# A change to a kernel

A Trainium2 kernel in raw Bass. Each change is traced through the code before it is run; then its result is given, and at the end why.

## The inputs

From the reference program:

~~~python
D_MODEL = 1024
BATCH = 1
SEQ = 512
DEPTH = 1
HEAD_DIM = 64
A_Q_HEADS = 8
A_KV_HEADS = 2
A_WINDOW = 128
B_GROUPS = ((128, 1), (512, 4), (2048, 16))
B_HEADS_PER_GROUP = 8
A_WIDTH = A_Q_HEADS * HEAD_DIM
B_WIDTH = B_HEADS_PER_GROUP * HEAD_DIM
N_BRANCHES = 2
N_BUCKETS = 32
MAX_DISTANCE = 1024
REL_HEADS = A_Q_HEADS + len(B_GROUPS) * B_HEADS_PER_GROUP
PROJ_SIZES = (A_WIDTH, A_KV_HEADS * HEAD_DIM, A_KV_HEADS * HEAD_DIM,
              len(B_GROUPS) * B_WIDTH, len(B_GROUPS) * B_WIDTH, len(B_GROUPS) * B_WIDTH,
              A_WIDTH, B_WIDTH, N_BRANCHES * D_MODEL)
IN_WIDTH = sum(PROJ_SIZES)
EPS = 1e-6
NEG_INF = -1e30
DEPTH_2 = 2
D_MIX = D_MODEL
A_HEADS = 4
A_WIDTH_2 = A_HEADS * HEAD_DIM
A_CHUNK = 128
B_HEADS = 8
B_DK = 64
B_DV = 64
B_WIDTH_2 = B_HEADS * B_DV
B_CONV = 4
B_CHUNK = 64
C_HEADS = 4
C_DK = 32
C_DV = 64
C_KEY = C_HEADS * C_DK
C_WIDTH = C_HEADS * C_DV
C_RANK = 16
C_TAU = 16.0
C_CHUNK = 64
D_FF = 2816
EPS_2 = 1e-5
def setup_inputs(seed=0):
    out = dict(first_inputs(seed))
    for name, value in second_inputs(seed + 1).items():
        if name != "x":
            out[name + "_2"] = value
    return out
def setup_inputs(seed=0):
    import zlib
    import numpy as np
    out = dict(_drawn_inputs(seed))
    spreads = {}
    factors = {'norm_gain': 8.0,
     'q_norm_a': 8.0,
     'k_norm_a': 8.0,
     'q_norm_b': 8.0,
     'k_norm_b': 8.0,
     'sink_a': 8.0,
     'b_merge': 8.0,
     'sgu_ln_g_2': 8.0,
     'sgu_ln_b_2': 58.326,
     'sgu_b_2': 3.52,
     'gdn_norm_g_2': 2.719,
     'gla_gate_up_2': 3.661,
     'gla_gate_b_2': 8.0,
     'gla_norm_g_2': 5.053}
    for name, (base, spread) in spreads.items():
        noise = np.random.default_rng([zlib.crc32(name.encode()), seed]).standard_normal(out[name].shape)
        drawn = base * np.exp(spread * noise) if base else spread * noise
        out[name] = jnp.asarray(drawn.astype(out[name].dtype))
    for name, factor in factors.items():
        out[name] = (out[name] * factor).astype(out[name].dtype)
    return out
~~~

## The kernel

This version passes the check below. Parts that the changes do not touch are left out, as marked.

~~~python
from contextlib import ExitStack
import numpy as np
import concourse.bass as bass
from concourse import mybir
F32 = mybir.dt.float32
F32R = mybir.dt.float32r
ALU = mybir.AluOpType
ACT = mybir.ActivationFunctionType
AXX = mybir.AxisListType.X
P = 128
TOK = 512
D = 1024
KT = D // P
DFF = 2816
FT = DFF // P
LAYERS = 2
# ... lines 17 to 19 left out
CH = 64
NCH = TOK // CH
PAIRS = 4
UP = 2 * FT // 2
DOWN = 2 * KT
INP = 14
# ... lines 26 to 28 left out
OFF_IN = UP + DOWN
# ... lines 30 to 78 left out
    put("keep", np.tile((np.arange(TOK) % CH != 0)[None, :], (P, 1)))
# ... lines 80 to 90 left out
CONST_AT, CONSTS = const_columns()
NC = CONSTS.shape[1]
PK_LN, PK_CONV, PK_GN, PK_LAN, PK_ALOG, PK_DT, PK_GB, PK_UP = 0, 48, 96, 97, 98, 99, 100, 104
NPK = 232
SG_G, SG_B, SG_BS, SG_W = 0, 256, 512, 768
# ... lines 96 to 110 left out
def program(nc, stream, pk, sg, consts, consts2, rel, p1, x_in, out):
    base = BASE
    with ExitStack() as ctx:
        scr_t = nc.dram_tensor("bias_rows", (4, P, 8, 512), F32)
# ... lines 115 to 138 left out
        pkt = sb("pkt", 196 + NC * 4 / K1 + 0.03125, [P, NPK])
# ... lines 140 to 147 left out
        tmp = sb("tmp", 168, [P, 6, TOK])
        zs = sb("zs", 180, [P, PAIRS, TOK])
        rows = sb("rows", 188, [P, TOK])
        gam = sb("gam", 190, [P, TOK])
# ... lines 152 to 158 left out
        nega = sb("nega", 192.875, [P, 8])
        state = sb("state", 193, [P, 2, PAIRS, CH])
        unew = sb("unew", 195, [P, PAIRS, CH])
        au = sb("au", 144, [P, 2, TOK])
        av = sb("av", 148, [P, 4, 256])
        cqk = sb("cqk", 152, [P, 2, TOK])
        cr = sb("cr", 156, [P, 2, TOK])
        cv = sb("cv", 160, [P, 4, 256])
        sgp = sb("sgp", 136, [P, NSG])
        bcum = sb("bcum", 164, [P, TOK])
        la = sb("la", 166, [P, TOK])
# ... lines 170 to 173 left out
        stat = sb("stat", 132, [P, 4, 6])
        mv = sb("mv", 132.125, [P, 4, 2])
        sgt = sb("sgt", 132.25, [P, 4])
        gtA = sb("gtA", 132.5, [P, NCH])
        cols = sb("cols", 206.25, [P, 8])
        ps = nc.alloc_psum_tensor("ps", [P, 8, TOK], F32)
# ... lines 180 to 183 left out
        sgw = sgp[:, SG_W:SG_W + 512].rearrange("p (h i) -> p h i", i=P)
# ... lines 185 to 210 left out
        def C(name, *shape):
            a, w = CONST_AT[name]
            v = cst[:, a:a + w]
            return v
# ... lines 215 to 220 left out
        def chunks(v):
            return v.rearrange("p (c t) -> p c t", t=CH)
        landed = [sem("landed0"), sem("landed1")]
        evac = [sem("evac0"), sem("evac1")]
# ... lines 225 to 227 left out
        def n_evac(l, p, off):
            n = (min(off, OFF_DN1) + (max(off - OFF_IN, 0) if off <= OFF_DN2 else OFF_DN2 - OFF_IN)) // 2
            if p:
                n += max(min(off, OFF_IN) - OFF_DN1, 0) // 2 + max(off - OFF_DN2, 0) // 2
            return l * (E0_PER + p * 2 * KT) + BASE_E + n
        def c_no(l, off):
            return l * PER + base + off
        BASE_E = base // 2
        E0_PER = (OFF_DN1 + OFF_DN2 - OFF_IN) // 2
        N_CHUNKS = base + LAYERS * PER + 2
# ... lines 238 to 292 stand in the diff
                            t = 2 * q + k
                            sh = 3 - tap
                            if tap == 2:
# ... lines 296 to 298 left out
                            y = qkv[:, t, sh:TOK]
                            m += 1
                            c = PK_CONV + 4 * t + tap
# ... lines 302 to 333 stand in the diff
                nc.vector.scalar_tensor_tensor(out=tiles[t], in0=tiles[t], scalar=factors[t], in1=tmp[:, 4 + t % 2, :],
                                               op0=ALU.mult, op1=ALU.mult).then_inc(s["hn_d"], 1)
                if then:
                    dve.wait_ge(s["hn_d"], n + 1)
                    then(t)
        HN = 8 + 2 + 4 + 0
        def qk_tiles():
            return [qkv[:, t, :] for t in range(8)]
        def o_tiles():
            return [oT[:, pr, :] for pr in range(PAIRS)]
        def oA_tiles():
            return [oA[:, a, :] for a in range(2)]
# ... lines 346 to 362 stand in the diff
                    mm = te.matmul(ps[64 * (c % 2):64 * (c % 2) + 64, h, (c // 2) * CH:(c // 2 + 1) * CH],
                                   tmp[32 * h:32 * h + 32, 1, c * CH:(c + 1) * CH],
                                   cqk[32 * h:32 * h + 32, 0, c * CH:(c + 1) * CH], start=True, stop=True)
            mm.then_inc(s["ga_ps2"], 1)
            pe.wait_ge(s["ga_dve"], l * 16 + 7)
            for t in range(4):
                mm = te.transpose(ps[:, 5, t * P:(t + 1) * P], cqk[:, 1, t * P:(t + 1) * P], C("ident"))
            mm.then_inc(s["ga_ps2"], 1)
            pe.wait_ge(s["ga_act2"], l * 1 + 1)
            pe.wait_ge(s["sg_dve"], l * 16 + 16)
            pe.sem_inc(s["apart_pe"], 1)
            for c in range(NCH):
                b, t = 64 * (c % 2), c // 2
                for h in range(4):
                    mm = te.matmul(ps[32 * h:32 * h + 32, 6 + c % 2, t * CH:(t + 1) * CH], kdA[b:b + 64, t, 32 * h:32 * h + 32],
                                   cv[b:b + 64, t, 64 * h:64 * h + 64], start=True, stop=True)
            mm.then_inc(s["ga_ps2"], 1)
            pe.wait_ge(s["ga_dve"], l * 16 + 16)
# ... lines 381 to 388 left out
            pe.wait_ge(s["hn_std"], l * 14 + 10)
            pe.sem_inc(s["apart_pe"], 1)
# ... lines 391 to 463 left out
            pe.sem_inc(s["apart_pe"], 1)
            HEADS = [(pr, b) for pr in range(PAIRS) for b in (0, 64)]
            for c in range(NCH):
                st = state[:, c % 2]
                pe.wait_ge(s["rc_st"], l * 9 + c + 1)
                pe.sem_inc(s["apart_pe"], 1)
                for pr, b in HEADS:
                    mm = te.matmul(ps[b:b + 64, 0, pr * CH:(pr + 1) * CH], nwT[b:b + 64, pr, c, :], st[b:b + 64, pr, :], start=True, stop=True)
                mm.then_inc(s["rc_u"], 1)
                pe.wait_ge(s["rc_un"], l * 8 + c + 1)
                pe.sem_inc(s["apart_pe"], 1)
                for pr, b in HEADS:
                    mm = te.matmul(ps[b:b + 64, 3, pr * CH:(pr + 1) * CH], kN[b:b + 64, pr, c, :], unew[b:b + 64, pr, :], start=True, stop=True)
                mm.then_inc(s["rc_ds"], 1)
                if c >= 2:
                    pe.wait_ge(s["rc_ov"], l * 8 + c - 1)
                    pe.sem_inc(s["apart_pe"], 1)
                for pr, b in HEADS:
                    dst = ps[b:b + 64, 1 + c % 2, pr * CH:(pr + 1) * CH]
                    te.matmul(dst, st[b:b + 64, pr, :], qT[b:b + 64, pr, c * CH:(c + 1) * CH], start=True, stop=False)
                    mm = te.matmul(dst, unew[b:b + 64, pr, :], pT[b:b + 64, pr, c, :], start=False, stop=True)
                mm.then_inc(s["rc_o"], 1)
            heads_norm_pe(pe, 4, hn + 10)
# ... lines 487 to 514 stand in the diff
            for a in range(2):
                for b in range(2):
                    ac.activation(oA[:, a, :].rearrange("p (t b i) -> p b t i", b=2, i=CH)[:, b], ps[:, 2 * a + b, 0:256].rearrange("p (t i) -> p t i", i=CH),
                                  ACT.Copy).then_inc(s["ga_o"], 1)
            act.wait_ge(s["ga_o"], l * 4 + 4)
            heads_norm_act(act, oA_tiles(), hn + 8, 1.0, eps_col("eps2"))
            ac.activation(gam[0:8, :], rows[0:8, :], ACT.Sigmoid).then_inc(s["gt_act"], 1)
            mix_hi(l, act, ((0, au[:, 0, :], "mixA", 1), (1, au[:, 1, :], "mixA", 2), (6, cr[:, 0, :], "mixC", 1), (7, cr[:, 1, :], "mixC", 2)), 0)
            act.wait_ge(s["tok_ps"], l * 2 + 1)
            ac.activation(kN[:, :, :, :], ps[:, 0:4, :].rearrange("p a (c t) -> p a c t", t=CH), ACT.Copy).then_inc(s["tok_sb"], 1)
            for pr in range(PAIRS):
                b4, d0 = 4 * (pr % 2), l * 44 + pr * 11 + 1
                act.wait_ge(s["dp_dve"], d0 + 2)
                ac.activation(tmp[:, 1, :], ps[:, b4, :], ACT.Exp).then_inc(s["dp_act"], 1)
                act.wait_ge(s["dp_dve"], d0 + 3)
                ac.activation(tmp[:, 2, :], tmp[:, 2, :], ACT.Exp).then_inc(s["dp_act"], 1)
                act.wait_ge(s["dp_dve"], d0 + 4)
                ac.activation(tmp[:, 0, :], tmp[:, 0, :], ACT.Exp, scale=-1.0).then_inc(s["dp_act"], 1)
            act.wait_ge(s["dp_dve"], l * 44 + 45)
            ac.activation(gtot[:, :, :], glast[:, :, :], ACT.Exp).then_inc(s["kv_act"], 1)
            ac.activation(egN[:, :, :], gN[:, :, :], ACT.Exp).then_inc(s["kv_act"], 1)
            act.wait_ge(s["kv_dve"], l * 6 + 1)
            ac.activation(kdN[:, :, :], kdN[:, :, :], ACT.Exp).then_inc(s["kv_act"], 1)
            with act.Fori(0, 5) as lev:
                for pr in range(PAIRS):
                    act.wait_ge(s["lv_x"], l * 20 + lev * 4 + pr + 5)
                    act.wait_ge(s["lv_t"], l * 20 + lev * 4 + pr + 1)
                    ac.activation(Xb[:, pr, :, :], chunks(ps[:, pr, :]), ACT.Copy).then_inc(s["lv_act"], 1)
            act.wait_ge(s["wu_ps"], l * 2 + 1)
            ac.activation(nwT[:, :, :, :], ps[:, 0:4, :].rearrange("p a (c t) -> p a c t", t=CH), ACT.Copy, scale=-1.0).then_inc(s["wu_sb"], 1)
# ... lines 545 to 549 left out
            heads_norm_act(act, o_tiles(), hn + 10, 1.0, eps_col("eps2"))
# ... lines 551 to 555 left out
        def mix_rest(l, pool, tiles, n0):
            for m, (k, src) in enumerate(tiles):
                pool.wait_ge(s["mix_hi"], l * 8 + n0 + m + 1)
                nc.gpsimd.tensor_tensor(xl[:, k, :], src, xh[:, k, :].bitcast(F32), ALU.subtract).then_inc(s["mix_lo"], 1)
        def mixer_pool(l, pool):
            gp = nc.gpsimd
            pool.wait_ge(s["sgp_in"], l * 16 + 16)
            gp.tensor_tensor(sgw, sgw, C("upper128").unsqueeze(1).to_broadcast([P, 4, P]), ALU.mult).then_inc(s["sg_pool"], 1)
            pool.wait_ge(s["sg_dve"], l * 16 + 13)
            gp.tensor_tensor(av[:, :, :], av[:, :, :], sgp[:, SG_G:SG_G + 256].unsqueeze(1).to_broadcast([P, 4, 256]), ALU.mult).then_inc(s["sg_pool"], 1)
            pool.wait_ge(s["sg_pool"], l * 3 + 2)
            gp.tensor_tensor(av[:, :, :], av[:, :, :], sgp[:, SG_B:SG_B + 256].unsqueeze(1).to_broadcast([P, 4, 256]), ALU.add).then_inc(s["sg_pool"], 1)
            mix_rest(l, pool, ((0, au[:, 0, :]), (1, au[:, 1, :]), (6, cr[:, 0, :]), (7, cr[:, 1, :])), 0)
            for pr in range(PAIRS):
# ... lines 570 to 572 left out
                gp.tensor_tensor(pT[:, pr], pT[:, pr], bc(C("upper64")), ALU.mult).then_inc(s["dp_pool"], 1)
                pool.wait_ge(s["dp_act"], l * 12 + pr * 3 + 2)
                pool.wait_ge(s["dp_pool"], p0)
                gp.tensor_tensor(chunks(tmp[:, 3, :]), chunks(tmp[:, 2, :]), bc(C("strict64")), ALU.mult).then_inc(s["dp_pool"], 1)
                pool.wait_ge(s["dp_dve"], d0 + 8)
                gp.tensor_tensor(chunks(tmp[:, 5, :]), LT[:, pr], bc(C("upT1")), ALU.mult).then_inc(s["dp_pool"], 1)
                pool.wait_ge(s["dp_pool"], p0 + 3)
                gp.tensor_tensor(TT[:, pr], bc(C("eye64")), chunks(tmp[:, 5, :]), ALU.subtract).then_inc(s["dp_pool"], 1)
                pool.wait_ge(s["dp_dve"], d0 + 10)
                gp.tensor_tensor(chunks(tmp[:, 4, :]), chunks(tmp[:, 4, :]), bc(C("low1")), ALU.mult).then_inc(s["dp_pool"], 1)
                pool.wait_ge(s["dp_pool"], p0 + 5)
                gp.tensor_tensor(Tm[:, pr], bc(C("eye64")), chunks(tmp[:, 4, :]), ALU.subtract).then_inc(s["dp_pool"], 1)
            a0 = CONST_AT["upT2"][0]
            with pool.Fori(0, 5) as lev:
                for pr in range(PAIRS):
                    pool.wait_ge(s["lv_x"], l * 20 + lev * 4 + pr + 1)
                    pool.sem_inc(s["apart_pool"], 1)
                    gp.tensor_tensor(chunks(tmp[:, pr, :]), LT[:, pr], bc(cst[:, bass.ds(lev * 64 + a0, 64)]), ALU.mult).then_inc(s["lv_pool"], 1)
            mix_rest(l, pool, [(2 + pr, oT[:, pr, :]) for pr in range(PAIRS)], 4)
        def mixer_dve(l, dve):
# ... lines 593 to 644 stand in the diff
            dve.wait_ge(s["ga_ps2"], l * 4 + 1)
            up4 = C("upper64").unsqueeze(1).to_broadcast([P, 16, CH])
            for h in range(4):
                ve.tensor_tensor(pA[:, h], ps[:, h, 0:256].rearrange("p (t i) -> p t i", i=CH), up4[:, 0:4, :], ALU.mult).then_inc(*((s["ga_dve"], 1) if h == 3 else (s["ga_pA"], 1)))
            dve.wait_ge(s["ga_ps2"], l * 4 + 3)
            for c in range(NCH - 1):
                ve.scalar_tensor_tensor(out=stA[:, c + 1, :], in0=stA[:, c, :], scalar=gtA[:, c:c + 1], in1=ps[:, 6 + c % 2, (c // 2) * CH:(c // 2 + 1) * CH],
                                        op0=ALU.mult, op1=ALU.add).then_inc(s["ga_dve"], 1)
                dve.wait_ge(s["ga_dve"], a0 + 9 + c)
            ve.memset(state[:, 0], 0.0).then_inc(s["rc_st"], 1)
            ve.memset(nega[0:1, 1:2], 0.0).then_inc(s["ga_dve"], 1)
            def gate(a):
                ve.tensor_tensor(cr[:, a, :], cr[:, a, :], oA[:, a, :], ALU.mult).then_inc(s["mixC"], 1)
            heads_norm_dve(dve, oA_tiles(), [pkt[:, PK_LAN:PK_LAN + 1]] * 2, hn + 8, gate)
# ... lines 659 to 665 left out
            for pr in range(PAIRS):
# ... lines 667 to 674 left out
                ve.tensor_tensor(chunks(tmp[:, 0, :]), R, col(gN[:, :, pr]), ALU.subtract).then_inc(s["dp_dve"], 1)
# ... lines 676 to 749 left out
        def block1_pool(pool):
# ... lines 751 to 761 left out
            for g in range(4):
                src = brow[0:8, g, :].unsqueeze(1).to_broadcast([8, P, 512])
                pool.dma_start(scr[g].rearrange("m h r -> h m r"), src).then_inc(s["b_scr"], 16)
            pool.wait_ge(s["b_scr"], 64)
            def toeplitz(g, dst, p0, n, m0, m, first):
                src = bass.AP(scr_t, g * P * 8 * 512 + first, [[8 * 512 - 1, n], [512, 8], [1, m]])
# ... lines 768 to 889 left out
        def block1_dve(dve, rest_chunk):
# ... lines 891 to 910 left out
            for gi, g in enumerate(ORDER):
                if gi:
                    dve.wait_ge(s["at_o"], 4 * gi)
                for kind in KINDS[g]:
                    p = n % 2
                    if kind[0] == "v":
# ... lines 917 to 919 left out
                        src = ps[:, 2 * p:2 * p + 2, 0:2 * w].rearrange("p a (b c) -> p a b c", b=2)
# ... lines 921 to 1029 left out
        def block1_pe(pe):
            te = nc.tensor
# ... lines 1032 to 1178 left out
        def _(pool):
            gp = nc.gpsimd
            def hidden_rest(l, w, i):
                n = l * 22 + w * 11 + i + 1
                pool.wait_ge(s["h_hi"], n)
                gp.tensor_tensor(hl[:, bass.ds(i * 2, 2), :], hf[:, :, :], hh[:, bass.ds(i * 2, 2), :].bitcast(F32), ALU.subtract).then_inc(s["h_lo"], 1)
            def norm_rest(l, w):
                for k in range(0, KT, 2):
                    pool.wait_ge(s["ln_h"], l * 24 + w * 8 + k + 1)
                    pool.wait_ge(s["ln_x"], l * 24 + w * 8 + k + 1)
# ... lines 1189 to 1194 stand in the diff
                pool.dma_start(pkt[:, :], pk[bass.ds(l, 1)].rearrange("a p n -> (a p) n")).then_inc(s["par_in"], 16)
                with pool.Fori(0, UP // 2) as i:
                    hidden_rest(l, 0, i)
# ... lines 1198 to 1205 left out
        def _(act):
# ... lines 1207 to 1211 left out
            def up(l, w, i, off):
                n = c_no(l, off) + i * 2
                act.wait_ge(s["used"], n + 1)
                act.wait_ge(evac[1], n_evac(l, 1, off) + i)
                ac.activation(sg_t[:, :, :], ps[:, 0:2, :], ACT.Silu).then_inc(evac[0], 1)
                round_chunk(n + 2, 0)
                act.wait_ge(evac[1], n_evac(l, 1, off) + i + 1)
                ac.activation(hh[:, bass.ds(i * 2, 2), :], hf[:, :, :], ACT.Copy).then_inc(s["h_hi"], 1)
                round_chunk(n + 3, 1)
            def norm(l, w):
                for k in range(KT):
# ... lines 1223 to 1225 left out
                    ac.activation(sq[:, k % 2, :], x[:, k, :], ACT.Square).then_inc(s["ln_sq"], 1)
                act.wait_ge(s["ln_var"], l * 24 + w * 8 + 8)
                ac.activation(std[:, :], ps[:, 5, :], ACT.Ln, bias=eps_col("eps_ln")).then_inc(s["ln_std"], 1)
# ... lines 1229 to 1262 left out
        def _(dve):
            ve = nc.vector
            def rest_chunk(n, p):
                dve.wait_ge(s["hi_done"], n + 1)
                ve.tensor_tensor(wl[:, p, :], raw[:, p, :], wh[:, p, :].bitcast(F32), ALU.subtract).then_inc(s["lo_done"], 1)
            def up(l, w, i, off):
                n = c_no(l, off) + i * 2
# ... lines 1270 to 1276 stand in the diff
                for q in range(2):
                    f = i * 2 + q
                    n = c_no(l, off) + i * 4 + q * 2
# ... lines 1280 to 1282 left out
                    ve.scalar_tensor_tensor(out=xf, in0=ps[:, 2 * q, :], scalar=0.5 / ALPHA, in1=xf, op0=ALU.mult, op1=ALU.add).then_inc(evac[1], 1)
                    dve.wait_ge(evac[1], n_evac(l, 1, off) + f + 1)
                    dve.wait_ge(s["z_sum"], l * 27 + w * 9 + f + 1)
                    ve.tensor_tensor(zacc[:, :], zacc[:, :], xf, ALU.add).then_inc(s["z_sum"], 1)
                    rest_chunk(n + 3, 1)
            def norm(l, w):
                dve.wait_ge(s["ln_mean"], l * 3 + w + 1)
                for k in range(KT):
                    ve.tensor_tensor(x[:, k, :], x[:, k, :], ps[:, 4, :], ALU.subtract).then_inc(s["ln_zc"], 1)
                dve.wait_ge(s["ln_rs"], l * 3 + w + 1)
                for k in range(KT + 3):
                    if k < KT:
                        c = PK_LN + 16 * w + k
                        ve.scalar_tensor_tensor(out=zn[:, k, :], in0=x[:, k, :], scalar=pkt[:, c:c + 1], in1=rstd[:, :], op0=ALU.mult, op1=ALU.mult).then_inc(s["ln_t"], 1)
                    j = k - 2
                    if j > 0 and j % 2:
                        dve.wait_ge(s["ln_h"], l * 24 + w * 8 + j + 1)
                        dve.wait_ge(s["ln_x"], l * 24 + w * 8 + j + 1)
                        ve.tensor_tensor(xl[:, j, :], x[:, j, :], xh[:, j, :].bitcast(F32), ALU.subtract).then_inc(xr[1], 1)
            dve.memset(cols[:, 0:1], EPS2 / ALPHA ** 2).then_inc(s["eps"], 1)
            dve.memset(cols[:, 1:2], EPS2).then_inc(s["eps"], 1)
            dve.memset(cols[:, 2:3], EPS_L2).then_inc(s["eps"], 1)
            dve.memset(nega[:, :], 0.0).then_inc(s["eps"], 1)
            dve.wait_ge(s["eps"], 4)
            dve.sem_inc(s["dp_dve"], 1)
            dve.sem_inc(s["lv_dve"], 8)
# ... lines 1309 to 1340 left out
        def _(pe):
            te = nc.tensor
# ... lines 1343 to 1357 left out
            def chunk_t(l, off, i, p, cols=256, order=range(KT), ready=None):
                n = c_no(l, off) + i
                pe.wait_ge(s["lo_done"], n + 1)
                if ready:
                    for m, k in enumerate(order):
                        ready(k)
                        for j in range(cols // P):
                            cs = slice(k * cols + j * P, k * cols + (j + 1) * P)
                            for a, (w, r) in enumerate(((wh, xh), (wh, xl), (wl, xh))):
                                mm = te.matmul(ps[:, 2 * p + j, :], w[:, p, cs], r[:, k, :], start=(m == 0 and a == 0), stop=(m == KT - 1 and a == 2))
                    mm.then_inc(s["used"], 1)
                    return
                for j in range(cols // P):
                    mm = accumulate(ps[:, 2 * p + j, :], range(KT),
                                    lambda w, k: w[:, p, k * cols + j * P:k * cols + (j + 1) * P],
                                    lambda k: xh[:, k, :], lambda k: xl[:, k, :], True, True)
                mm.then_inc(s["used"], 1)
# ... lines 1375 to 1384 left out
            def up(l, w, i, off, ready=None):
                for p in range(2):
                    pe.wait_ge(evac[p], n_evac(l, p, off) + i)
# ... lines 1388 to 1390 left out
            def down(l, w, i, off):
                for q in range(2):
                    pe.wait_ge(evac[1], n_evac(l, 1, off) + i * 2 + q - (1 if q else 1))
# ... lines 1394 to 1399 left out
            def norm(l, w):
                pe.wait_ge(s["z_sum"], l * 27 + w * 9 + 9)
                te.matmul(ps[:, 4, :], C("feat_mean"), zacc[:, :], start=True, stop=True).then_inc(s["ln_mean"], 1)
                for k in range(KT):
                    pe.wait_ge(s["ln_sq"], l * 24 + w * 8 + k + 1)
                    te.matmul(ps[:, 5, :], C("feat_mean"), sq[:, k % 2, :], start=(k == 0), stop=(k == KT - 1)).then_inc(s["ln_var"], 1)
            pe.wait_ge(s["c_in"], 16)
            pe.wait_ge(s["c2_in"], 16)
            pe.sem_inc(s["lv_x"], 4)
            pe.sem_inc(s["lv_t"], 4)
            block1_pe(pe)
            with pe.Fori(0, LAYERS) as l:
# ... lines 1412 to 1418 stand in the diff
                with pe.Fori(0, KT // 2) as i:
                    down(l, 0, i, OFF_DN1)
                norm(l, 0)
                in_products_pe(l, pe, chunk_t, chunk_n, normed(l, 1))
                mixer_pe(l, pe)
                for j in range(OUTP):
                    pe.wait_ge(evac[j % 2], n_evac(l, j % 2, OFF_OUT) + j // 2)
                    order = (0, 1, 6, 7, 2, 3, 4, 5)
                    chunk_t(l, OFF_OUT, j, j % 2, order=order,
                            ready=None if j else lambda k: pe.wait_ge(s["mix_lo"], l * 8 + order.index(k) + 1))
                norm(l, 1)
# ... lines 1430 to 1436 stand in the diff
                with pe.Fori(0, KT // 2) as i:
                    down(l, 1, i, OFF_DN2)
                norm(l, 2)
def blocks(w, cols):
    k, n = w.shape
    return w.reshape(k // P, P, n // cols, cols).transpose(2, 1, 0, 3).reshape(n // cols, P, k // P * cols)
def pad(c):
    out = np.zeros(c.shape[:2] + (2048,), c.dtype)
    out[:, :, :c.shape[2]] = c
    return out
def up_chunks(w1, w3):
    return np.stack([blocks(w1, 256), blocks(w3, 256)], 1).reshape(-1, P, 2048)
def down_chunks(w2):
    b = w2.reshape(2, FT // 2, P, KT, P).transpose(3, 0, 2, 1, 4).reshape(2 * KT, P, FT // 2 * P)
    return pad(b)
def layer_chunks(a, l):
    w = a["w_in_2"][l]
    small = np.zeros((D, P), w.dtype)
# ... lines 1455 to 1462 stand in the diff
    pk = np.zeros((P, NPK), np.float32)
    for w, (g, b) in enumerate((("ln1_g_2", "ln1_b_2"), ("ln2_g_2", "ln2_b_2"), ("ln3_g_2", "ln3_b_2"))):
# ... lines 1465 to 1469 left out
    pk[32:40, PK_ALOG] = a["gdn_a_log_2"][l]
    pk[32:40, PK_DT] = a["gdn_dt_bias_2"][l]
    pk[:, PK_GB] = a["gla_gate_b_2"][l]
    pk[64:80, PK_UP:PK_UP + P] = a["gla_gate_up_2"][l]
# ... lines 1474 to 1507 left out
def lay_out(a):
# ... lines 1509 to 1512 left out
    small = [layer_params(a, l) for l in range(LAYERS)]
# ... lines 1514 to 1534 left out
~~~

## The check

Each version is built for the chip and then run in the instruction-level simulator with its race detector on. The run must end, and the outputs must be finite and agree with the reference within bounds. A version can fail by a data race, a semaphore race, a deadlock, NaN or inf, wrong values, a read of memory that it has not written, or a refusal by the build. The simulator fills memory that was never written with NaN and refuses most reads of bytes that still belong to an earlier tile.

## Change 1, to the kernel above

~~~diff
--- before.py
+++ after.py
@@ -238,55 +238,102 @@
         def eps_col(name):
             k = ("eps_ln", "eps2", "eps_l2").index(name)
             return cols[:, k:k + 1]
+        IN_ROWS, IN_CQK, IN_CV, IN_AU, IN_AV, IN_CR, IN_Z = range(6, 13)
         def in_products_pe(l, pe, chunk_t, chunk_n, ready):
+            te = nc.tensor
             for j in range(INP):
                 pe.wait_ge(evac[j % 2], n_evac(l, j % 2, OFF_IN) + j // 2)
-                if j in (1, 6):
+                if j in (IN_CV, IN_AV):
                     chunk_n(l, OFF_IN, j, j % 2)
                 else:
-                    chunk_t(l, OFF_IN, j, j % 2, 128 if j == 7 else 256, ready=None if j else ready)
+                    chunk_t(l, OFF_IN, j, j % 2, 128 if j == IN_ROWS else 256, ready=None if j else ready)
+                if 2 <= j < 6:
+                    heads_norm_pe(pe, 2, l * 14 + 2 * (j - 2), first=(j == 2))
+                if j == IN_CQK:
+                    pe.wait_ge(evac[0], n_evac(l, 0, OFF_IN) + IN_ROWS // 2 + 1)
+                    te.matmul(ps[:, 4, :], pkt[64:80, PK_UP:PK_UP + P], rows[64:80, :], start=True, stop=True).then_inc(s["ga_ps"], 1)
+                if j == IN_Z:
+                    pe.wait_ge(s["sg_pool"], l * 3 + 3)
+                    for a in range(2):
+                        for t in range(4):
+                            for b in range(2):
+                                h = 2 * a + b
+                                mm = te.matmul(ps[64 * b:64 * b + 64, 6 + a, t * P:(t + 1) * P], av[:, t, 64 * h:64 * h + 64],
+                                               sgw[:, h, :], start=True, stop=True)
+                        mm.then_inc(s["sg_ps"], 1)
         def in_products_act(l, act, round_chunk):
             ac = nc.scalar
-            into = {0: (au, ACT.Gelu_apprx_tanh), 1: (av, ACT.Gelu_apprx_tanh), 2: (zs[:, 0:2, :], ACT.Silu),
-                    3: (zs[:, 2:4, :], ACT.Silu), 5: (cr, ACT.Silu)}
+            into = {IN_AU: (au, ACT.Gelu_apprx_tanh), IN_AV: (av, ACT.Gelu_apprx_tanh), IN_Z: (zs[:, 0:2, :], ACT.Silu),
+                    IN_Z + 1: (zs[:, 2:4, :], ACT.Silu), IN_CR: (cr, ACT.Silu)}
             for j in range(INP):
                 p = j % 2
                 n = c_no(l, OFF_IN) + j
                 act.wait_ge(s["used"], n + 1)
                 if j in into:
                     dst, fn = into[j]
-                    if j == 1:
-                        src = ps[:, 2:4, :].rearrange("p a (b c) -> p (a b) c", b=2)
+                    if j == IN_AV:
+                        src = ps[:, 2 * p:2 * p + 2, :].rearrange("p a (b c) -> p (a b) c", b=2)
                     else:
                         src = ps[:, 2 * p:2 * p + 2, :]
                     ac.activation(dst[:, :, :], src, fn).then_inc(evac[p], 1)
-                if j >= 8:
-                    q = j - 8
+                if j < 6:
                     for k in range(2):
-                        t = 2 * q + k
+                        t = 2 * j + k
                         ac.activation(qkv[:, t, :], ps[:, 2 * p + k, :], ACT.Copy, scale=pkt[:, PK_CONV + 4 * t + 3:PK_CONV + 4 * t + 4]).then_inc(s["conv_a"], 1)
                 round_chunk(n + 2, p)
-                if j >= 9:
-                    conv_silu(l, act, j - 9)
-            conv_silu(l, act, 5)
+                if 1 <= j <= 6:
+                    conv_silu(l, act, j - 1)
+                if 1 <= j < 5:
+                    act.wait_ge(s["conv_s"], l * 6 + j)
+                    norm_squares(act, qk_tiles()[2 * j - 2:2 * j], l * 14 + 2 * (j - 1), first=(j == 1))
+                if 2 <= j < 6:
+                    norm_roots(act, 2, l * 14 + 2 * (j - 2), 64.0, eps_col("eps_l2"), first=(j == 2))
+                if j == IN_CQK:
+                    gates_act(l, act)
+                if j == IN_AU:
+                    act.wait_ge(s["ga_dve"], l * 16 + 3)
+                    ac.activation(tmp[:, 0, :], bcum[:, :], ACT.Exp, scale=1 / 16).then_inc(s["ga_act"], 1)
+                    ac.activation(tmp[:, 1, :], bcum[:, :], ACT.Exp, scale=-1 / 16).then_inc(s["ga_act"], 1)
+                    ac.activation(gtA[:, :], chunks(bcum[:, :])[:, :, 63], ACT.Exp, scale=1 / 16).then_inc(s["ga_act"], 1)
+                    act.wait_ge(s["ga_dve"], l * 16 + 4)
+                    ac.activation(tmp[:, 2, :], tmp[:, 2, :], ACT.Exp, scale=1 / 16).then_inc(s["ga_act"], 1)
+                if j == IN_CR:
+                    act.wait_ge(s["sg_dve"], l * 16 + 8)
+                    ac.activation(sgt[:, :], mv[:, :, 1], ACT.Sqrt, bias=eps_col("eps2")).then_inc(s["sg_act"], 1)
+        def gates_act(l, act):
+            ac = nc.scalar
+            act.wait_ge(s["ga_ps"], l + 1)
+            ac.activation(la[:, :], ps[:, 4, :], ACT.Abs, bias=pkt[:, PK_GB:PK_GB + 1]).then_inc(s["ga_act"], 1)
+            act.wait_ge(evac[0], n_evac(l, 0, OFF_IN) + IN_ROWS // 2 + 1)
+            ac.activation(tmp[32:40, 3, :], rows[32:40, :], ACT.Abs, bias=pkt[32:40, PK_DT:PK_DT + 1]).then_inc(s["gt_act"], 1)
+            act.wait_ge(s["ga_act"], l * 7 + 1)
+            ac.activation(la[:, :], la[:, :], ACT.Exp, scale=-1.0).then_inc(s["ga_act"], 1)
+            act.wait_ge(s["gt_act"], l * 5 + 1)
+            ac.activation(tmp[32:40, 3, :], tmp[32:40, 3, :], ACT.Exp, scale=-1.0).then_inc(s["gt_act"], 1)
+            ac.activation(nega[32:40, 0:1], pkt[32:40, PK_ALOG:PK_ALOG + 1], ACT.Exp).then_inc(s["gt_act"], 1)
+            act.wait_ge(s["ga_act"], l * 7 + 2)
+            ac.activation(la[:, :], la[:, :], ACT.Ln, bias=1.0).then_inc(s["ga_act"], 1)
+            act.wait_ge(s["gt_act"], l * 5 + 2)
+            ac.activation(tmp[32:40, 3, :], tmp[32:40, 3, :], ACT.Ln, bias=1.0).then_inc(s["gt_act"], 1)
         def conv_silu(l, act, q):
-            act.wait_ge(evac[q % 2], n_evac(l, q % 2, OFF_IN) + (q + 8) // 2 + 1)
+            act.wait_ge(evac[q % 2], n_evac(l, q % 2, OFF_IN) + q // 2 + 1)
             nc.scalar.activation(qkv[:, 2 * q:2 * q + 2, :], qkv[:, 2 * q:2 * q + 2, :], ACT.Silu).then_inc(s["conv_s"], 1)
         def in_products_dve(l, dve, rest_chunk):
             ve = nc.vector
             for j in range(INP):
                 p = j % 2
                 n = c_no(l, OFF_IN) + j
-                if j in (4, 6, 7):
+                if j in (IN_ROWS, IN_CQK, IN_CV):
                     dve.wait_ge(s["used"], n + 1)
-                    if j == 4:
-                        ve.tensor_copy(cqk[:, :, :], ps[:, 0:2, :]).then_inc(evac[p], 1)
-                    if j == 6:
-                        ve.tensor_copy(cv[:, :, :], ps[:, 0:2, :].rearrange("p a (b c) -> p (a b) c", b=2)).then_inc(evac[p], 1)
-                    if j == 7:
-                        ve.tensor_copy(rows[:, :], ps[:, 2, :]).then_inc(evac[p], 1)
-                if j >= 8:
-                    q = j - 8
+                    banks = ps[:, 2 * p:2 * p + 2, :]
+                    if j == IN_CQK:
+                        ve.tensor_copy(cqk[:, :, :], banks).then_inc(evac[p], 1)
+                    if j == IN_CV:
+                        ve.tensor_copy(cv[:, :, :], banks.rearrange("p a (b c) -> p (a b) c", b=2)).then_inc(evac[p], 1)
+                    if j == IN_ROWS:
+                        ve.tensor_copy(rows[:, :], ps[:, 2 * p, :]).then_inc(evac[p], 1)
+                if j < 6:
+                    q = j
                     m = 0
                     for tap in (2, 1, 0):
                         for k in range(2):
@@ -302,32 +349,88 @@
                             ve.scalar_tensor_tensor(out=y, in0=ps[:, 2 * p + k, 0:TOK - sh], scalar=pkt[:, c:c + 1], in1=y,
                                                     op0=ALU.mult, op1=ALU.add).then_inc(*((s["conv_d"], 1) if m < 6 else (evac[p], 1)))
                 rest_chunk(n + 2, p)
-        def heads_norm_act(act, tiles, n0, scale, eps, first=False):
-            ac = nc.scalar
+                if 2 <= j < 6:
+                    q = j - 2
+                    heads_norm_dve(dve, qk_tiles()[2 * q:2 * q + 2], [0.125 if q < 2 else 1.0] * 2, l * 14 + 2 * q, first=(q == 0))
+                if j == IN_CV:
+                    gates_dve(l, dve)
+                if j == IN_AU:
+                    decayed_qk(l, dve)
+                if j == IN_CR:
+                    spatial_norm(l, dve)
+        def gates_dve(l, dve):
+            ve = nc.vector
+            a0 = l * 16
+            dve.wait_ge(s["ga_act"], l * 7 + 3)
+            ve.tensor_scalar(bcum[:, :], ps[:, 4, :], pkt[:, PK_GB:PK_GB + 1], 0.0, ALU.add, ALU.min).then_inc(s["ga_dve"], 1)
+            dve.wait_ge(s["ga_dve"], a0 + 1)
+            ve.tensor_tensor(la[:, :], bcum[:, :], la[:, :], ALU.subtract).then_inc(s["ga_dve"], 1)
+            dve.wait_ge(s["ga_dve"], a0 + 2)
+            ve.tensor_tensor_scan(bcum[:, :], C("keep"), la[:, :], 0.0, ALU.mult, ALU.add).then_inc(s["ga_dve"], 1)
+            dve.wait_ge(s["ga_dve"], a0 + 3)
+            ve.tensor_tensor(chunks(tmp[:, 2, :]), chunks(bcum[:, :])[:, :, 63].unsqueeze(2).to_broadcast([P, NCH, CH]), chunks(bcum[:, :]),
+                             ALU.subtract).then_inc(s["ga_dve"], 1)
+            dve.wait_ge(s["gt_act"], l * 5 + 4)
+            ve.tensor_scalar(rows[32:40, :], rows[32:40, :], pkt[32:40, PK_DT:PK_DT + 1], 0.0, ALU.add, ALU.max).then_inc(s["gt_dve"], 1)
+            dve.wait_ge(s["gt_dve"], l * 4 + 1)
+            ve.tensor_tensor(rows[32:40, :], rows[32:40, :], tmp[32:40, 3, :], ALU.add).then_inc(s["gt_dve"], 1)
+            dve.wait_ge(s["gt_dve"], l * 4 + 2)
+            ve.tensor_scalar(rows[32:40, :], rows[32:40, :], nega[32:40, 0:1], -1.0, ALU.mult, ALU.mult).then_inc(s["gt_dve"], 1)
+            dve.wait_ge(s["gt_dve"], l * 4 + 3)
+            ve.tensor_tensor_scan(gam[32:40, :], C("keep")[32:40, :], rows[32:40, :], 0.0, ALU.mult, ALU.add).then_inc(s["gt_dve"], 1)
+        def decayed_qk(l, dve):
+            ve = nc.vector
+            a0 = l * 16
+            dve.wait_ge(s["ga_act"], l * 7 + 5)
+            ve.scalar_tensor_tensor(out=cqk[:, 0, :], in0=cqk[:, 0, :], scalar=32.0 ** -0.5, in1=tmp[:, 0, :], op0=ALU.mult, op1=ALU.mult).then_inc(s["ga_dve"], 1)
+            ve.tensor_tensor(tmp[:, 1, :], tmp[:, 1, :], cqk[:, 1, :], ALU.mult).then_inc(s["ga_dve"], 1)
+            dve.wait_ge(s["ga_act"], l * 7 + 7)
+            dve.wait_ge(s["ga_dve"], a0 + 6)
+            ve.tensor_tensor(cqk[:, 1, :], cqk[:, 1, :], tmp[:, 2, :], ALU.mult).then_inc(s["ga_dve"], 1)
+        def spatial_norm(l, dve):
+            ve = nc.vector
+            g0 = l * 16
+            dve.wait_ge(evac[0], n_evac(l, 0, OFF_IN) + IN_AV // 2 + 1)
+            for t in range(4):
+                ve.bn_stats(stat[:, t, :], av[:, t, :]).then_inc(s["sg_dve"], 1)
+            for t in range(4):
+                dve.wait_ge(s["sg_dve"], g0 + t + 1)
+                dve.sem_inc(s["apart_dve"], 1)
+                ve.bn_aggr(mv[:, t, :], stat[:, t, :]).then_inc(s["sg_dve"], 1)
+            dve.wait_ge(s["sg_act"], l + 1)
+            ve.reciprocal(sgt[:, :], sgt[:, :]).then_inc(s["sg_dve"], 1)
+            dve.wait_ge(s["sg_dve"], g0 + 9)
+            for t in range(4):
+                ve.tensor_scalar(av[:, t, :], av[:, t, :], mv[:, t, 0:1], sgt[:, t:t + 1], ALU.subtract, ALU.mult).then_inc(s["sg_dve"], 1)
+        def norm_squares(act, tiles, n0, first=False, t0=0):
+            for t, tile in enumerate(tiles):
+                if not first:
+                    act.wait_ge(s["hn_ps"], n0 + t - 1)
+                nc.scalar.activation(tmp[:, (t0 + t) % 2, :], tile, ACT.Square).then_inc(s["hn_sq"], 1)
+        def norm_roots(act, tiles, n0, scale, eps, first=False, t0=0):
+            for t in range(tiles):
+                act.wait_ge(s["hn_ps"], n0 + t + 1)
+                if not first:
+                    act.wait_ge(s["hn_rc"], n0 + t - 1)
+                nc.scalar.activation(tmp[:, 2 + (t0 + t) % 2, :], ps[:, 6 + (t0 + t) % 2, :], ACT.Sqrt, scale=scale, bias=eps).then_inc(s["hn_std"], 1)
+        def heads_norm_act(act, tiles, n0, scale, eps):
             for t in range(len(tiles) + 1):
                 if t < len(tiles):
-                    n = n0 + t
-                    if t or not first:
-                        act.wait_ge(s["hn_ps"], n - 1)
-                    ac.activation(tmp[:, t % 2, :], tiles[t], ACT.Square).then_inc(s["hn_sq"], 1)
+                    norm_squares(act, tiles[t:t + 1], n0 + t, t0=t)
                 if t:
-                    n = n0 + t - 1
-                    act.wait_ge(s["hn_ps"], n + 1)
-                    if t > 1 or not first:
-                        act.wait_ge(s["hn_rc"], n - 1)
-                    ac.activation(tmp[:, 2 + (t - 1) % 2, :], ps[:, 6 + (t - 1) % 2, :], ACT.Sqrt, scale=scale, bias=eps).then_inc(s["hn_std"], 1)
+                    norm_roots(act, 1, n0 + t - 1, scale, eps, t0=t - 1)
         def heads_norm_pe(pe, n_tiles, n0, first=False):
             for t in range(n_tiles):
                 n = n0 + t
                 pe.wait_ge(s["hn_sq"], n + 1)
-                if t or not first:
+                if not first:
                     pe.wait_ge(s["hn_std"], n - 1)
                 nc.tensor.matmul(ps[:, 6 + t % 2, :], C("head_mean"), tmp[:, t % 2, :], start=True, stop=True).then_inc(s["hn_ps"], 1)
-        def heads_norm_dve(dve, tiles, factors, n0, then=None):
+        def heads_norm_dve(dve, tiles, factors, n0, then=None, first=False):
             for t in range(len(tiles)):
                 n = n0 + t
                 dve.wait_ge(s["hn_std"], n + 1)
-                if t >= 2:
+                if not first:
                     dve.wait_ge(s["hn_d"], n - 1)
                 nc.vector.reciprocal(tmp[:, 4 + t % 2, :], tmp[:, 2 + t % 2, :]).then_inc(s["hn_rc"], 1)
                 dve.wait_ge(s["hn_rc"], n + 1)
@@ -346,17 +449,6 @@
         def mixer_pe(l, pe):
             te = nc.tensor
             hn = l * 14
-            heads_norm_pe(pe, 8, hn, first=True)
-            pe.wait_ge(evac[1], n_evac(l, 1, OFF_IN) + 4)
-            te.matmul(ps[:, 4, :], pkt[64:80, PK_UP:PK_UP + P], rows[64:80, :], start=True, stop=True).then_inc(s["ga_ps"], 1)
-            pe.wait_ge(s["sg_pool"], l * 3 + 3)
-            for a in range(2):
-                for t in range(4):
-                    for b in range(2):
-                        h = 2 * a + b
-                        mm = te.matmul(ps[64 * b:64 * b + 64, 6 + a, t * P:(t + 1) * P], av[:, t, 64 * h:64 * h + 64],
-                                       sgw[:, h, :], start=True, stop=True)
-                mm.then_inc(s["sg_ps"], 1)
             pe.wait_ge(s["ga_dve"], l * 16 + 6)
             for c in range(NCH):
                 for h in range(4):
@@ -487,28 +579,6 @@
         def mixer_act(l, act):
             ac = nc.scalar
             hn = l * 14
-            heads_norm_act(act, qk_tiles(), hn, 64.0, eps_col("eps_l2"), first=True)
-            act.wait_ge(s["sg_dve"], l * 16 + 8)
-            ac.activation(sgt[:, :], mv[:, :, 1], ACT.Sqrt, bias=eps_col("eps2")).then_inc(s["sg_act"], 1)
-            act.wait_ge(s["ga_ps"], l + 1)
-            ac.activation(la[:, :], ps[:, 4, :], ACT.Abs, bias=pkt[:, PK_GB:PK_GB + 1]).then_inc(s["ga_act"], 1)
-            act.wait_ge(evac[1], n_evac(l, 1, OFF_IN) + 4)
-            ac.activation(tmp[32:40, 3, :], rows[32:40, :], ACT.Abs, bias=pkt[32:40, PK_DT:PK_DT + 1]).then_inc(s["gt_act"], 1)
-            act.wait_ge(s["ga_act"], l * 7 + 1)
-            ac.activation(la[:, :], la[:, :], ACT.Exp, scale=-1.0).then_inc(s["ga_act"], 1)
-            act.wait_ge(s["gt_act"], l * 5 + 1)
-            ac.activation(tmp[32:40, 3, :], tmp[32:40, 3, :], ACT.Exp, scale=-1.0).then_inc(s["gt_act"], 1)
-            ac.activation(nega[32:40, 0:1], pkt[32:40, PK_ALOG:PK_ALOG + 1], ACT.Exp).then_inc(s["gt_act"], 1)
-            act.wait_ge(s["ga_act"], l * 7 + 2)
-            ac.activation(la[:, :], la[:, :], ACT.Ln, bias=1.0).then_inc(s["ga_act"], 1)
-            act.wait_ge(s["gt_act"], l * 5 + 2)
-            ac.activation(tmp[32:40, 3, :], tmp[32:40, 3, :], ACT.Ln, bias=1.0).then_inc(s["gt_act"], 1)
-            act.wait_ge(s["ga_dve"], l * 16 + 3)
-            ac.activation(tmp[:, 0, :], bcum[:, :], ACT.Exp, scale=1 / 16).then_inc(s["ga_act"], 1)
-            ac.activation(tmp[:, 1, :], bcum[:, :], ACT.Exp, scale=-1 / 16).then_inc(s["ga_act"], 1)
-            ac.activation(gtA[:, :], chunks(bcum[:, :])[:, :, 63], ACT.Exp, scale=1 / 16).then_inc(s["ga_act"], 1)
-            act.wait_ge(s["ga_dve"], l * 16 + 4)
-            ac.activation(tmp[:, 2, :], tmp[:, 2, :], ACT.Exp, scale=1 / 16).then_inc(s["ga_act"], 1)
             act.wait_ge(s["ga_ps2"], l * 4 + 2)
             ac.activation(kdA[:, :, :].rearrange("p a b -> p (a b)"), ps[:, 5, :], ACT.Copy).then_inc(s["ga_act2"], 1)
             act.wait_ge(s["ga_ps2"], l * 4 + 4)
@@ -593,52 +663,13 @@
             ve = nc.vector
             hn = l * 14
             g0 = l * 16
-            dve.wait_ge(s["conv_s"], l * 6 + 6)
-            heads_norm_dve(dve, qk_tiles(), [0.125] * 4 + [1.0] * 4, hn)
-            dve.wait_ge(evac[1], n_evac(l, 1, OFF_IN) + 1)
-            for t in range(4):
-                ve.bn_stats(stat[:, t, :], av[:, t, :]).then_inc(s["sg_dve"], 1)
-            for t in range(4):
-                dve.wait_ge(s["sg_dve"], g0 + t + 1)
-                dve.sem_inc(s["apart_dve"], 1)
-                ve.bn_aggr(mv[:, t, :], stat[:, t, :]).then_inc(s["sg_dve"], 1)
-            dve.wait_ge(s["sg_act"], l + 1)
-            ve.reciprocal(sgt[:, :], sgt[:, :]).then_inc(s["sg_dve"], 1)
-            dve.wait_ge(s["sg_dve"], g0 + 9)
-            for t in range(4):
-                ve.tensor_scalar(av[:, t, :], av[:, t, :], mv[:, t, 0:1], sgt[:, t:t + 1], ALU.subtract, ALU.mult).then_inc(s["sg_dve"], 1)
             a0 = l * 16
-            dve.wait_ge(s["ga_act"], l * 7 + 3)
-            ve.tensor_scalar(bcum[:, :], ps[:, 4, :], pkt[:, PK_GB:PK_GB + 1], 0.0, ALU.add, ALU.min).then_inc(s["ga_dve"], 1)
-            dve.wait_ge(s["ga_dve"], a0 + 1)
-            ve.tensor_tensor(la[:, :], bcum[:, :], la[:, :], ALU.subtract).then_inc(s["ga_dve"], 1)
-            dve.wait_ge(s["ga_dve"], a0 + 2)
-            ve.tensor_tensor_scan(bcum[:, :], C("keep"), la[:, :], 0.0, ALU.mult, ALU.add).then_inc(s["ga_dve"], 1)
-            dve.wait_ge(s["ga_dve"], a0 + 3)
-            ve.tensor_tensor(chunks(tmp[:, 2, :]), chunks(bcum[:, :])[:, :, 63].unsqueeze(2).to_broadcast([P, NCH, CH]), chunks(bcum[:, :]),
-                             ALU.subtract).then_inc(s["ga_dve"], 1)
-            dve.wait_ge(s["ga_act"], l * 7 + 5)
-            ve.scalar_tensor_tensor(out=cqk[:, 0, :], in0=cqk[:, 0, :], scalar=32.0 ** -0.5, in1=tmp[:, 0, :], op0=ALU.mult, op1=ALU.mult).then_inc(s["ga_dve"], 1)
-            ve.tensor_tensor(tmp[:, 1, :], tmp[:, 1, :], cqk[:, 1, :], ALU.mult).then_inc(s["ga_dve"], 1)
-            dve.wait_ge(s["ga_act"], l * 7 + 7)
-            dve.wait_ge(s["ga_dve"], a0 + 6)
-            ve.tensor_tensor(cqk[:, 1, :], cqk[:, 1, :], tmp[:, 2, :], ALU.mult).then_inc(s["ga_dve"], 1)
-            dve.wait_ge(s["gt_act"], l * 5 + 4)
-            ve.tensor_scalar(rows[32:40, :], rows[32:40, :], pkt[32:40, PK_DT:PK_DT + 1], 0.0, ALU.add, ALU.max).then_inc(s["gt_dve"], 1)
-            dve.wait_ge(s["gt_dve"], l * 4 + 1)
-            ve.tensor_tensor(rows[32:40, :], rows[32:40, :], tmp[32:40, 3, :], ALU.add).then_inc(s["gt_dve"], 1)
-            dve.wait_ge(s["gt_dve"], l * 4 + 2)
-            ve.tensor_scalar(rows[32:40, :], rows[32:40, :], nega[32:40, 0:1], -1.0, ALU.mult, ALU.mult).then_inc(s["gt_dve"], 1)
-            dve.wait_ge(s["gt_dve"], l * 4 + 3)
-            ve.tensor_tensor_scan(gam[32:40, :], C("keep")[32:40, :], rows[32:40, :], 0.0, ALU.mult, ALU.add).then_inc(s["gt_dve"], 1)
             for a in range(2):
                 dve.wait_ge(s["sg_ps"], l * 2 + a + 1)
                 z4 = ps[:, 6 + a, :].rearrange("p (t i) -> p t i", i=P)
                 bs = sgp[:, SG_BS + a * P:SG_BS + (a + 1) * P].unsqueeze(1).to_broadcast([P, 4, P])
                 ve.tensor_tensor(z4, z4, bs, ALU.add).then_inc(s["sg_dve"], 1)
                 dve.wait_ge(s["sg_dve"], g0 + 14 + a)
-                if a == 0:
-                    pass
                 ve.tensor_tensor(au[:, a, :], au[:, a, :], ps[:, 6 + a, :], ALU.mult).then_inc(s["mixA"], 1)
             dve.wait_ge(s["mixA"], l * 2 + 2)
             ve.memset(stA[:, 0, :], 0.0).then_inc(s["sg_dve"], 1)
@@ -1189,6 +1220,7 @@
                     gp.tensor_tensor(xl[:, k, :], x[:, k, :], xh[:, k, :].bitcast(F32), ALU.subtract).then_inc(xr[0], 1)
             block1_pool(pool)
             pool.sem_inc(s["dp_pool"], 1)
+            pool.sem_inc(s["h_lo"], 1)
             with pool.Fori(0, LAYERS) as l:
                 for r in range(2):
                     pool.wait_ge(xr[r], l * 12 + 4)
@@ -1270,7 +1302,7 @@
                 rest_chunk(n + 2, 0)
                 dve.wait_ge(s["used"], n + 2)
                 dve.wait_ge(evac[0], n_evac(l, 0, off) + i + 1)
-                dve.wait_ge(s["h_lo"], l * 22 + w * 11 + i)
+                dve.wait_ge(s["h_lo"], l * 22 + w * 11 + i + 1)
                 ve.tensor_tensor(hf[:, :, :], ps[:, 2:4, :], sg_t[:, :, :], ALU.mult).then_inc(evac[1], 1)
                 rest_chunk(n + 3, 1)
             def down(l, w, i, off):
@@ -1412,7 +1444,7 @@
                 up(l, 0, 0, OFF_UP1, normed(l, 0))
                 with pe.Fori(1, UP // 2) as i:
                     up(l, 0, i, OFF_UP1)
-                pe.wait_ge(s["h_lo"], l * 22 + 11)
+                pe.wait_ge(s["h_lo"], l * 22 + 12)
                 pe.wait_ge(evac[0], n_evac(l, 0, OFF_DN1))
                 pe.wait_ge(evac[1], n_evac(l, 1, OFF_DN1))
                 pe.sem_inc(s["apart_pe"], 1)
@@ -1430,7 +1462,7 @@
                 up(l, 1, 0, OFF_UP2, normed(l, 2))
                 with pe.Fori(1, UP // 2) as i:
                     up(l, 1, i, OFF_UP2)
-                pe.wait_ge(s["h_lo"], l * 22 + 22)
+                pe.wait_ge(s["h_lo"], l * 22 + 23)
                 pe.wait_ge(evac[0], n_evac(l, 0, OFF_DN2))
                 pe.wait_ge(evac[1], n_evac(l, 1, OFF_DN2))
                 pe.sem_inc(s["apart_pe"], 1)
@@ -1455,8 +1487,8 @@
     small[:, 64:80] = w[:, 3344:3360]
     small[:, 32:40] = w[:, 2568:2576]
     small[:, 0:8] = w[:, 2560:2568]
-    order = [blocks(w[:, c:c + 256], 256) for c in (0, 256, 2048, 2304, 2576, 3088, 2832)]
-    order += [pad(blocks(small, P))] + [blocks(w[:, 512 + 256 * q:768 + 256 * q], 256) for q in range(6)]
+    order = [blocks(w[:, c:c + 256], 256) for c in (512, 768, 1024, 1280, 1536, 1792)]
+    order += [pad(blocks(small, P))] + [blocks(w[:, c:c + 256], 256) for c in (2576, 2832, 0, 256, 3088, 2048, 2304)]
     return [up_chunks(a["ffn1_w1_2"][l], a["ffn1_w3_2"][l]), down_chunks(a["ffn1_w2_2"][l])] + order + [
         blocks(a["w_out_2"][l], 256), up_chunks(a["ffn2_w1_2"][l], a["ffn2_w3_2"][l]), down_chunks(a["ffn2_w2_2"][l])]
 def layer_params(a, l):
~~~

### Trace

1. The hunks, in the diff's order.
- Hunk 1a: in-product chunks are renumbered. QKV is j=0..5, ROWS=6, CQK=7, CV=8, AU=9, AV=10, CR=11, Z=12 and 13.
- Hunk 1b: head norms (tmp slots 0..5, banks 6/7, `hn_*`), the gate matmul (bank 4, `ga_ps`) and the spatial matmuls (banks 6/7, `sg_ps`) move into the PE loop.
- Hunk 1c: the matching ACT work (`ga_act`, `gt_act`, `sg_act`) moves into the ACT loop. The z evacuation by ACT is now last.
- Hunks 1d and 2: DVE gets `gates_dve`, `decayed_qk`, `spatial_norm` and a `first` flag. The norm helpers are split.
- Hunks 3, 4 and 5: the moved blocks leave `mixer_pe`, `mixer_act` and `mixer_dve`, together with the waits on `conv_s` 6 and `evac[1]`.
- Hunks 6 to 9: `h_lo` is seeded with 1, and its waits rise by 1.
- Hunk 10: the host order of the weight blocks changes.

2. Host order against the indices. Columns 512..1792 are six q/k/v blocks, then `small`, then 2576 (cqk), 2832 (cv), 0 (au), 256 (av), 3088 (cr), 2048 and 2304 (z). In the old list 2576 was j=4 (cqk), 3088 j=5 (cr) and 2832 j=6 (cv). Every name still meets its own columns. `chunk_n` is used for 8 and 10 (cv, av), as it was for the same data at 6 and 1. The 128-column case is j=6, matching `pad(blocks(small, P))`.

3. Evacuation counts. Each j increments `evac[j % 2]` once: DVE for 0..8, ACT for 9..13. Can the two engines' increments cross? PE waits `n_evac + j//2` before chunk j. ACT's increment at j=10 therefore follows `used` of chunk 10, which follows DVE's increment for chunk 8. Ordered. ROWS is the fourth on `evac[0]` (6//2+1=4), AV the sixth (10//2+1=6), and `conv_silu(q)` waits q//2+1. All match.

4. Head norms, base l*14 dropped. ACT j=1 waits `conv_s` 1 and squares tiles 0 and 1. PE j=2 multiplies them. ACT j=2 squares tiles 2 and 3 after `hn_ps` 1 and 2, then takes roots 0 and 1. DVE j=2 waits `hn_std` 1 and 2. At j=3, PE waits `hn_sq` 3,4 and `hn_std` 1,2, all supplied at ACT j=2; ACT roots 2,3 wait `hn_rc` 1,2 from DVE j=2. At j=5, PE handles 6 and 7, whose squares ACT made at j=4. There is no cycle, and eight tiles are covered. The later call at `hn + 8` now waits `hn_d` hn+7 and hn+8, which eight increments satisfy.

5. Is the removed `conv_s` 6 wait missed for v? `conv_silu(5)` runs at ACT j=6, ahead of the `ga_act` increments DVE waits on from j=8. The Trainium skill gives ScalarE a strict FIFO queue. The readers of the v tiles are in left-out lines, so nothing is charged here.

6. Gates. PE j=7 waits ROWS evacuated, then writes bank 4. ACT j=7 waits `ga_ps` and brings `ga_act` to 3 and `gt_act` to 4. Its write to `tmp[32:40, 3]` follows the wait for ROWS, which DVE issued after the tile-7 reciprocal it had already waited for through `hn_rc`. DVE j=8 brings `ga_dve` to 4. ACT j=9 needs `ga_dve` 3 and 4 and brings `ga_act` to 7. DVE j=9 needs `ga_act` 5 and 7 and brings `ga_dve` to 7. The DVE read of `cqk` at j=9 follows its own copy at j=7 through PE's `evac[1]` wait, `used` of chunk 9 and `ga_act`. Closed.

7. Spatial part. DVE j=11 waits AV and brings `sg_dve` to 8. ACT j=11 makes the root, and DVE goes on to 13. Pool reaches `sg_pool` 3, and PE j=12 uses banks 6 and 7, whose last roots precede `sg_dve` 13. The DMA that raises `sgp_in` is in left-out lines, so whether it comes early enough cannot be read here.

8. `h_lo`. The seed is 1 and the waits are i+1, 12 and 23 against the former i, 11 and 22. The first DVE wait is for 1, met by `pool.sem_inc(s["h_lo"], 1)`. Equivalent.

9. What keeps banks 0..3 safe when `mixer_pe` begins? Its first matmuls write `ps[64 * (c % 2):..., h, (c // 2) * CH:...]` for h = 0..3, so all of banks 0, 1, 2 and 3. The only wait left in front of them is `pe.wait_ge(s["ga_dve"], l * 16 + 6)`. Chunk 12 filled banks 0 and 1 and chunk 13 filled banks 2 and 3. Their reader is ACT: `ac.activation(dst[:, :, :], src, fn).then_inc(evac[p], 1)` into `zs`.

10. Does `ga_dve` 6 follow those reads? By step 6 it is raised by the second instruction of `decayed_qk` at DVE j=9. That depends on ACT only up to j=9 and on no read of chunk 12 or 13. In the old code `ga_dve` 6 came after the DVE's whole in-product loop, whose last chunks 12 and 13 DVE evacuated itself, and z was chunks 2 and 3. That ordering is gone.

11. Other PE waits that could close it. Before chunk 12: `evac[0]` base+6, meaning chunk 10. Before chunk 13: `evac[1]` base+6, meaning chunk 11. At j=12: `sg_pool` 3, which leads back to ACT's root at j=11. The loop then ends and `mixer_pe` starts. No wait asks for `evac[0]` base+7 or `evac[1]` base+7 before the matmuls. These lines stand printed from the top of `in_products_pe` and of `mixer_pe` to the first matmul.

12. By hand, layer 0: PE finishes chunk 13 and increments `used`, which is what lets ACT start its Silu over banks 2 and 3. PE meets `ga_dve` 6, already reached, and at c=0 writes columns 0..63 of banks 0, 1, 2 and 3. The h=2 and h=3 writes land in the banks ACT is reading, with nothing ordering them. The chunk-12 read of banks 0 and 1 is unordered too, though chunk 13's matmuls give it time. The Trainium skill says a TensorE write beside a ScalarE read in one bank and quadrant raises a PSUM collision, and that the hardware does not arbitrate. The bytes also overlap, so z could take wrong values.

13. Weighing. The missing order exists on every schedule in both layers. The `sgp_in` timing is only an open question. Counts, host order and the norm pipeline hold. The forecast is a race report in PSUM between ACT's z evacuation (chunk 13, banks 2 and 3 most directly) and the first matmuls of `mixer_pe`.

Verdict before the run: it fails with a data race (chance of passing: 4 in 100).

### Result

The version failed with a data race.

~~~text
PsumBankConflict: PSUM bank conflict (core 0): PE WRITE(ps) and the earlier Activation READ(ps) both use PSUM bank 0, partitions 0-31, and nothing orders them: the earlier instruction is Activation instruction #460 and engine PE is only synchronized with Activation instructions through #459.
Prior Instruction I-1896 : ACT Activation wait:S[used]>=R[Activation_tmp_1893] out=[dt.float32@zs_74_set:[[2048, 128], [1, 1024]]] in=[dt.float32@ps_set:[[4096, 128], [1, 1024]], 0, 1, 0] func=ActivationFunctionType.Silu  update:S[evac0]++1
Current Instruction I-9858 :  PE Matmult wait:S[ga_dve]>=R[PE_tmp_9855] out=[dt.float32@ps_set:[[4096, 64], [1, 64]]] in=[dt.float32@cqk_89_set:[[1024, 32], [1, 64]], dt.float32@tmp_73_set+512:[[3072, 32], [1, 64]]] start_tensor_calc=True stop_tensor_calc=True tile_size=(32, 64) tile_position=(0, 0) 
~~~

## Trying a fix

Steps 9 to 12 found this. Activation #460 is chunk 12's Silu into `zs`, raising `evac0`; the PE write in bank 0 is the first `mixer_pe` matmul, whose `ga_dve` wait reaches only #459. Chunk 13 leaves banks 2 and 3 equally open, so both `evac` counts are needed.

~~~diff
--- before.py
+++ after.py
@@ -450,4 +450,6 @@
             te = nc.tensor
             hn = l * 14
+            for p in range(2):
+                pe.wait_ge(evac[p], n_evac(l, p, OFF_IN) + INP // 2)
             pe.wait_ge(s["ga_dve"], l * 16 + 6)
             for c in range(NCH):
~~~

Chunks 12 and 13 are the seventh on their semaphores, and `INP // 2` is 7, so PE now waits for both z reads before writing banks 0 to 3. ACT makes those increments before any wait on `ga_ps2`, so no cycle arises. The next `evac` increments belong to the output products, after these waits. A second fault could hide behind the first, in the later mixer or in left-out aliases, but the printed orders there hold. Chance of passing: 86 in 100.

The patched version passed the check.

The run confirms that waiting for both z evacuations is enough in the simulator's check; the patched version was not run on a chip. The patch cures the fault and keeps every moved block where the change put it. PE now starts no `mixer_pe` matmul before the last two Silus have finished. Two sentences of the try need mending. The `ga_dve` wait itself reaches back only to ACT's work at j=9; the order through #459 fits PE's earlier wait for `sg_pool` 3, which leads back to ACT's root at j=11. Nor are both `evac` counts shown to be needed: ACT runs its instructions in order, so the `evac[1]` count for chunk 13 also comes after chunk 12's Silu. The `evac[1]` half was not tested alone.

## Why change 1 failed

The deciding rule is in the Trainium skill's page PSUM — Partial Sum Buffer: a TensorE write and a ScalarE read in one bank and quadrant need an order between them. Before the change z was chunks 2 and 3, and DVE evacuated the last two chunks itself and waited for `conv_s` 6 ahead of the gate work behind `ga_dve` 6. Without that order the two accesses could collide on a chip, and since the bytes overlap as well, `zs` could take wrong values.

The trace in hindsight. The forecast was right, with the right cause. Steps 9 to 11 decided it. Step 13 put chunk 13, "banks 2 and 3 most directly", first, while the check reported the chunk 12 pair, which step 12 had also called unordered. Steps 5 and 7 left the readers of the v tiles and the `sgp_in` timing open because those lines are left out. The patched version leaves both as the change made them, so its pass settles them for the simulator only. The pass also supports the counts in steps 3, 4, 6 and 8. The word "Equivalent" in step 8 is too strong: the old first DVE wait was for a count of 0, while the new one holds DVE's first `hf` write behind Pool's seed, which stands after `block1_pool(pool)`.

To carry over. When work is moved earlier or chunks are reordered, check for each PSUM bank and quadrant that every access by one engine is still ordered after the earlier accesses there by the other engines, through its own wait or an earlier one, since a semaphore count raised earlier may no longer imply it.
